# A change to a kernel

A Trainium2 kernel in raw Bass. Each change is traced through the code before it is run; then its result is given, and at the end why.

## The inputs

From the reference program:

~~~python
D_MODEL = 1024
BATCH = 1
SEQ = 512
DEPTH = 2
DEC_BATCH = 8
DEC_SEQ = 8
PAST_LEN = 2048
PAGE_SIZE = 128
N_MIXERS = 2
N_CONV = (DEPTH + 1) // 2
N_ATTN = DEPTH // 2
E_CONV = D_MODEL
CONV_WIDTH = 31
HEAD_DIM = 64
N_HEADS = D_MODEL // HEAD_DIM
E_ATTN = N_HEADS * HEAD_DIM
GROUPS = ((128, 1), (512, 4), (2048, 16))
N_GROUPS = len(GROUPS)
MAX_DIL = 16
Q_BLOCK = 128
ALPHA = (2.0 * DEPTH) ** 0.25
BETA = (8.0 * DEPTH) ** -0.25
LN_EPS = 1e-5
NEG_INF = -1e30
kernel_name = "gated_conformer_conv_dilated_swa_deepnorm_step"
_drawn_inputs = setup_inputs
def setup_inputs(seed: int = 0) -> dict:
    key = jax.random.key(seed)
    ks = jax.random.split(key, 20)
    f32 = jnp.float32
    nrm = lambda k, s: jax.random.normal(k, s, f32)
    kv_shape = lambda w: (N_ATTN, DEC_BATCH, min(w, PAST_LEN), 2, N_HEADS, HEAD_DIM)
    return {
        "x_prompt": nrm(ks[0], (BATCH, SEQ, D_MODEL)),
        "x_sample": nrm(ks[1], (DEC_BATCH, DEC_SEQ, D_MODEL)),
        "cache_kv_w128_d1": nrm(ks[2], kv_shape(GROUPS[0][0])),
        "cache_kv_w512_d4": nrm(ks[3], kv_shape(GROUPS[1][0])),
        "cache_kv_w2048_d16": nrm(ks[4], kv_shape(GROUPS[2][0])),
        "state_conv": 0.5 * nrm(ks[5], (N_CONV, DEC_BATCH, CONV_WIDTH - 1, E_CONV)),
        "conv_w_in": nrm(ks[6], (N_CONV, D_MODEL, 3 * E_CONV)) * D_MODEL ** -0.5,
        "conv_dw_w": nrm(ks[7], (N_CONV, CONV_WIDTH, E_CONV)) * CONV_WIDTH ** -0.5,
        "conv_dw_b": 0.02 * nrm(ks[8], (N_CONV, E_CONV)),
        "conv_ln_g": 1.0 + 0.02 * nrm(ks[9], (N_CONV, E_CONV)),
        "conv_ln_b": 0.02 * nrm(ks[10], (N_CONV, E_CONV)),
        "conv_w_out": nrm(ks[11], (N_CONV, E_CONV, D_MODEL)) * (E_CONV ** -0.5 * BETA),
        "attn_w_in": nrm(ks[12], (N_ATTN, D_MODEL, (3 * N_GROUPS + 1) * E_ATTN)) * D_MODEL ** -0.5,
        "attn_w_out": nrm(ks[13], (N_ATTN, E_ATTN, D_MODEL)) * (E_ATTN ** -0.5 * BETA),
        "norm_g": 1.0 + 0.02 * nrm(ks[14], (DEPTH, D_MODEL)),
        "norm_b": 0.02 * nrm(ks[15], (DEPTH, D_MODEL)),
    }
def setup_inputs(seed=0):
    import zlib
    import numpy as np
    out = dict(_drawn_inputs(seed))
    spreads = {}
    factors = {'conv_dw_b': 8.0, 'conv_ln_g': 8.0, 'conv_ln_b': 8.0}
    for name, (base, spread) in spreads.items():
        noise = np.random.default_rng([zlib.crc32(name.encode()), seed]).standard_normal(out[name].shape)
        drawn = base * np.exp(spread * noise) if base else spread * noise
        out[name] = __import__('jax').numpy.asarray(drawn.astype(out[name].dtype))
    for name, factor in factors.items():
        out[name] = (out[name] * factor).astype(out[name].dtype)
    return out
~~~

## The kernel

This version passes the check below. Parts that the changes do not touch are left out, as marked.

~~~python
from contextlib import ExitStack
import concourse.bass as bass
from concourse import mybir
import numpy as np
F32 = mybir.dt.float32
F32R = mybir.dt.float32r
ALU = mybir.AluOpType
ACT = mybir.ActivationFunctionType
P = 128
D = 1024
KC = D // P
SEQ = 512
NB = 8
NQ = 8
NS = NB * NQ
NT = NS + SEQ
NCL = 4
W = 31
HALO = W - 1
HD = 64
# ... lines 21 to 23 left out
HG = 4
TILES = 1 + 4 + 8
GROUP_OF = [0] + [1] * 4 + [2] * 8
FIRST_OF = (0, 1, 5)
# ... lines 28 to 36 left out
N_OUT0 = U_IN0
# ... lines 38 to 56 left out
SPLIT = NS + 2 * P
# ... lines 58 to 61 left out
IB = P // NCL
BW = 4 * P
KEY_AT = (P, 0, 0, 0)
HELD = 4
# ... lines 66 to 76 left out
END_Z = (6, 7, 0, 1, 2, 3)
# ... lines 78 to 82 left out
Z_AT = [CONV_UNITS.index(("z", j)) for j in range(KC)]
END_AT = Z_AT[END_Z[0]]
# ... lines 85 to 87 left out
AHEAD = 2
SLOTS = 6
VALUE_TAP = 10
def build(nc, d, o):
    with ExitStack() as ctx:
        def sb(name, shape, dt=F32, where=ctx):
            return where.enter_context(nc.sbuf_tensor(name, shape, dt))
        def sem(name):
            return ctx.enter_context(nc.semaphore(name))
        act_hi = sb("act_hi", [P, KC, NT], F32R)
        act_lo = sb("act_lo", [P, KC, NT], F32R)
        with ExitStack() as whole:
            res = sb("res", [P, KC, NT], where=whole)
# ... lines 101 to 105 left out
        ones = sb("ones", [P, P])
# ... lines 107 to 112 left out
        with ExitStack() as lay0:
            with ExitStack() as early:
                u_in = sb("u_in", [P, KC, UW], where=early)
                prod = sb("prod", [P, NS, W], where=early)
                bands = sb("bands", [P, 2, NCL, PACKS, IB], where=early)
                tap_rep = sb("tap_rep", [P, NCL, VR], where=early)
                odd_sum = sb("odd_sum", [P, 2, SEQ], where=early)
                ident32 = sb("ident32", [P, IB], where=early)
            mid_hi = sb("mid_hi", [P, KC, NT], F32R, where=lay0)
            mid_lo = sb("mid_lo", [P, KC, NT], F32R, where=lay0)
            neg_mean = sb("neg_mean", [P, NT], where=lay0)
            std = sb("std", [P, NT], where=lay0)
            rstd = sb("rstd", [P, NT], where=lay0)
            beyond = sb("beyond", [P, 1120], where=lay0)
            with ExitStack() as copied_u:
                u_rep = sb("u_rep", [P, NCL, UR], where=copied_u)
            zs = sb("zs", [P, KC, NT], where=lay0)
            sg = sb("sg", [P, 2, NT], where=lay0)
            sq = sb("sq", [P, 2, NT], where=lay0)
# ... lines 132 to 137 stand in the diff
            ys = sb("ys", [P, KC, NS], where=tail)
            ys_sq = sb("ys_sq", [P, KC, NS], where=tail)
            neg_mean1 = sb("neg_mean1", [P, SEQ], where=tail)
            std1 = sb("std1", [P, SEQ], where=tail)
            rstd1 = sb("rstd1", [P, SEQ], where=tail)
            sq1 = sb("sq1", [P, 2, SEQ], where=tail)
            x_all = sb("x_all", [P, SEQ], where=tail)
            y_norm = sb("y_norm", [P, 5, NS], where=tail)
        with ExitStack() as lay1:
            qT = sb("qT", [P, NG, SEQ], where=lay1)
# ... lines 148 to 150 left out
            zT = sb("zT", [P, SEQ], where=lay1)
            probs = sb("probs", [P, HELD, BW], where=lay1)
            probsT = sb("probsT", [P, 2, 4, NCL, NCL, IB], where=lay1)
# ... lines 154 to 171 left out
        pair = [ctx.enter_context(nc.psum_tensor(f"pair{x}", [P, 1024], F32)) for x in "ABCD"]
        A, B, C, DD = pair
# ... lines 174 to 194 left out
        conv = sem("conv")
        conv_done = sem("conv_done")
        conv_ready = sem("conv_ready")
        prod_done = sem("prod_done")
        sconv = sem("sconv")
        conv_shift_sum = sem("conv_shift_sum")
        conv_shift_ready = sem("conv_shift_ready")
        conv_sq = sem("conv_sq")
# ... lines 203 to 208 stand in the diff
        conv_cent = sem("conv_cent")
        conv_scaled = sem("conv_scaled")
        conv_act = sem("conv_act")
        gated = sem("gated")
        mid_hi_done = sem("mid_hi_done")
        mid_split = sem("mid_split")
        out_part = sem("out_part")
        out_done = sem("out_done")
# ... lines 217 to 313 left out
        def _(sp):
# ... lines 315 to 328 left out
            def store_u(j):
                sp.wait_ge(u_done, 2 * j + 2)
                sp.wait_ge(state_in, 16)
                sp.dma_start(o["conv_p"][:, j, :], u_in[:, j, SEQ:SEQ + HALO]).then_inc(u_stored, 16)
                sp.dma_start(o["conv_s"][:, j, :], u_in[:, j, US + NQ * NB:UW]).then_inc(u_stored, 16)
            def load_x(h):
                sp.dma_start(res[:, 2 * h:2 * h + 2, :], d["xT"][:, 2 * h:2 * h + 2, :]).then_inc(x_in[h], 16)
# ... lines 336 to 342 left out
            def load_masks():
                for c in range(NCL):
                    rows = slice(c * IB, (c + 1) * IB)
                    near = d["mask_p"][IB:2 * IB, c, 0:NCL * P].rearrange("p (c i) -> p c i", c=NCL)
                    for back in range(2):
                        sp.dma_start(mask_p[rows, back, :].rearrange("p (c i) -> p c i", c=NCL),
                                     near[:, :, back * IB:(back + 1) * IB]).then_inc(consts_in[2], 16)
# ... lines 350 to 452 left out
        def _(pe):
            def unit(n, s, src_hi, src_lo):
                pe.wait_ge(w_split, LAND + n + 1)
                for k in range(KC):
                    for q, (w, x) in enumerate(((w_hi, src_hi), (w_hi, src_lo), (w_lo, src_hi))):
                        first, last = k == 0 and q == 0, k == KC - 1 and q == 2
                        lhs = w[:, s, k * P:(k + 1) * P]
                        pe.matmul(tok(s, 0, SPLIT), lhs, x[:, k, 0:SPLIT], start=first, stop=last)
                        mm = pe.matmul(tok(s, SPLIT, NT), lhs, x[:, k, SPLIT:NT], start=first, stop=last)
                mm.then_inc(proj_done, 1)
            def product(out, p, k, q, hi, lo_):
                w = (hi_of(p), hi_of(p), lo_of(p))[q]
                x = (hi, lo_, hi)[q]
                first, last = k == 0 and q == 0, k == KC - 1 and q == 2
                lhs = w[:, k * P:(k + 1) * P]
                pe.matmul(tok(out, 0, SPLIT), lhs, x[:, k, 0:SPLIT], start=first, stop=last)
                return pe.matmul(tok(out, SPLIT, NT), lhs, x[:, k, SPLIT:NT], start=first, stop=last)
            def released(p):
# ... lines 471 to 473 left out
                elif kind == "value":
                    pe.wait_ge(u_done, 2 * j + 2)
                elif j in MIDS:
# ... lines 477 to 479 left out
            def conv_unit(p):
# ... lines 481 to 483 left out
                for k in range(KC):
                    if p == 0:
                        pe.wait_ge(x_split, k + 1)
                    for q in range(3):
                        mm = product(p % 2, p, k, q, act_hi, act_lo)
                mm.then_inc(proj_done, 1)
            def conv_taps(j):
                pe.wait_ge(bands_done, j + 1)
                pe.wait_ge(rep_in, 16 * NCL * (j + 1))
                if j:
                    pe.wait_ge(conv_done, j)
                for m in range(PACKS):
                    for g in range(NCL):
# ... lines 497 to 517 stand in the diff
                if j == 2:
                    pe.wait_ge(conv_done, 1)
                    pe.wait_ge(sconv, 2)
                    pe.matmul(C[:, 0:SEQ], ones[:, :], res[:, 0, NS:NT], start=True, stop=True)
                    pe.matmul(DD[:, 512:512 + NS], ones[:, :], res[:, 0, 0:NS], start=True, stop=True)\
                        .then_inc(conv_shift_sum, 1)
# ... lines 524 to 543 stand in the diff
            for k in range(KC):
                pe.wait_ge(mid_split, k + 1)
                for m in (2, 3, 0, 1) if k < KC - 1 else range(4):
                    if k == 0 and m < 2:
                        pe.wait_ge(silu_done, KC - 1 + m)
                    for q in range(3):
                        mm = product(m, N_OUT0 + m, k, q, mid_hi, mid_lo)
                    if k == KC - 1:
                        mm.then_inc(proj_done, 1)
            def out_sum_of(x, of, first, last):
                pe.matmul(tok(x, 0, SPLIT), ones[:, :], of[:, 0:SPLIT], start=first, stop=last)
                return pe.matmul(tok(x, SPLIT, NT), ones[:, :], of[:, SPLIT:NT], start=first, stop=last)
            for m in range(4, KC):
                pe.wait_ge(w_split, LAND + N_OUT0 + m + 1)
                pe.wait_ge(out_part, m - 3 if m < 6 else m - 1)
                for k in range(KC):
                    for q in range(3):
                        mm = product(m % 2, N_OUT0 + m, k, q, mid_hi, mid_lo)
                mm.then_inc(proj_done, 1)
                if m == 4:
                    pe.wait_ge(out_done, 1)
                    pe.wait_ge(out_part, 3)
                    out_sum_of(2, res[:, 0, :], True, True).then_inc(shift_sum, 1)
# ... lines 567 to 572 left out
            out_sum_of(2, res[:, KC - 1, :], False, True).then_inc(out_sum, 1)
            for k in (KC - 2, KC - 1):
                pe.wait_ge(out_sq, k + 1)
                mm = out_sum_of(3, sq[:, k % 2, :], False, k == KC - 1)
            mm.then_inc(out_sqsum, 1)
# ... lines 578 to 581 left out
            for ks in (*((k,) for k in range(KC - 2)), (KC - 2, KC - 1)):
                pe.wait_ge(y_split, ks[-1] + 1)
                for m in range(4):
                    for k in ks:
                        for q in range(3):
                            mm = product(m, N_IN1 + m, k, q, act_hi, act_lo)
                    if ks[-1] == KC - 1:
                        mm.then_inc(proj_done, 1)
            for i in (1, 3, 4, 5):
                pe.wait_ge(consts_in[i], 16)
            def tile_ready(hg, t):
                T = hg * TILES_HG + t
                pe.wait_ge(tile_in[T % RING], (T // RING + 1) * 16)
            def score_rows(t, S, cols, first, last, keys):
                for ch in range(2):
                    for b in range(4):
                        mm = pe.matmul(S[32 * b:32 * b + 32, cols],
# ... lines 599 to 601 left out
            def key_tiles(hg, bh, lo_, hi_):
                last = hg == HG - 1
                S = (A, C)[bh] if last else pair[2 + bh]
# ... lines 605 to 622 left out
            def turn_rows(hg, bh, T):
# ... lines 624 to 626 left out
                for g in range(NG):
                    mm = pe.transpose(T[0:NS, 512 + g * P:512 + (g + 1) * P],
                                      s_probs[:, bh, NG * P + g * NS:NG * P + (g + 1) * NS], ident[:, :])
                mm.then_inc(spt_done, 1)
            def value_tiles(hg, bh, lo_, hi_):
                last = hg == HG - 1
# ... lines 633 to 637 left out
                for t in range(lo_, hi_):
# ... lines 639 to 642 left out
                    for b in range(4):
                        mm = pe.matmul(C[32 * b:32 * b + 32, at:at + 2 * P], p_col[:, t, 32 * b:32 * b + 32],
                                       ring[:, (hg * TILES_HG + tt) % RING, b * 2 * P:(b + 1) * 2 * P],
                                       start=t == 0, stop=t == TILES - 1)
                    mm.then_inc(tile_used, 1)
# ... lines 648 to 651 left out
            def rows_to_columns(hg, bh):
# ... lines 653 to 656 left out
                for ch in range(2):
                    mm = pe.matmul(C[:, at + ch * 4 * NQ:at + (ch + 1) * 4 * NQ], o_own(bh)[:, ch * P:(ch + 1) * P],
                                   pick[:, :], start=True, stop=True)
                mm.then_inc(sot_done, 1)
            def turn_probs(chunk, b):
                for h in range(2):
                    u = 2 * b + h
                    T = turned_bank(b, h)
# ... lines 665 to 667 left out
                    for at in range(KEY_AT[b], BW, P):
                        mm = pe.transpose(T[:, at:at + P], probs[:, u % HELD, at:at + P], ident[:, :])
                    mm.then_inc(pt_done, 1)
# ... lines 671 to 677 left out
            def mix_classes(chunk):
                for g in range(1, NG):
                    for c in range(NCL):
                        for h in range(2):
                            mm = pe.matmul(DD[HD * h:HD * h + HD, c * P:(c + 1) * P], v_nat[:, g, c, HD * h:HD * h + HD],
                                           probsT[:, h, 1 + g, c, :, :].rearrange("p b i -> p (b i)"),
                                           start=False, stop=g == NG - 1 and c == NCL - 1, skip_group_check=True)
                mm.then_inc(o_done, 1)
# ... lines 686 to 692 left out
            def group(hg, first):
# ... lines 694 to 699 left out
                def scores(ch, b):
                    chunk = hg * 2 + ch
                    S = [score_bank(ch, b, h) for h in range(2)]
# ... lines 703 to 719 left out
                    for g in range(1, NG):
                        for c in range(NCL):
                            at = NS + c * P
                            for h in range(2):
                                mm = pe.matmul(S[h][c * IB:(c + 1) * IB, (1 + g) * P:(2 + g) * P],
# ... lines 725 to 794 left out
            def prompt_half(m, half):
# ... lines 796 to 800 left out
                for k in range(half * KC // 2, (half + 1) * KC // 2):
                    if m == 0:
                        pe.wait_ge(mid1_split[k % 2], k // 2 + 1)
                    for q, (w, x) in enumerate(((w_hi, mid1_hi[:, k, :]), (w_hi, mid1_lo(k)), (w_lo, mid1_hi[:, k, :]))):
                        mm = pe.matmul(unit_bank(m), w[:, s, k * P:(k + 1) * P], x,
                                       start=k == 0 and q == 0, stop=k == KC - 1 and q == 2)
                if half:
                    mm.then_inc(proj_done, 1)
            def sample_unit(m, ks):
                for k in ks:
# ... lines 811 to 814 left out
                    mm = pe.matmul(DD[:, m * NS:(m + 1) * NS], w, res[:, k, 0:NS], start=m == 0 and k == 0,
# ... lines 816 to 842 left out
            pe.matmul(DD[:, 512:512 + SEQ], ones[:, :], x_all[:, :], start=True, stop=True).then_inc(ln_sum, 1)
            for m in range(LAND + 1, KC):
                mm = sample_unit(m, (KC - 2, KC - 1))
            mm.then_inc(proj_done, 1)
            for k in range(KC):
                pe.wait_ge(ln_sq, k + 1)
                pe.matmul(A[:, 0:SEQ], ones[:, :], sq1[:, k % 2, :], start=k == 0, stop=k == KC - 1).then_inc(ln_sqsum, 1)
            pe.wait_ge(sample_out, 4)
            pe.matmul(A[:, 512:512 + NS], ones[:, :], y_norm[:, 0, :], start=True, stop=True).then_inc(ln_sum, 1)
            pe.wait_ge(sample_out, 8)
            pe.matmul(A[:, 512 + NS:512 + 2 * NS], ones[:, :], y_norm[:, 2, :], start=True, stop=True).then_inc(ln_sqsum, 1)
        @block.scalar
        def _(act):
            def split_hi(base, it, per, m):
# ... lines 857 to 860 left out
                act.activation(w_hi[:, m % 2, :], landing[:, m % LAND, :], ACT.Copy).then_inc(hi_done, 1)
            def hi0(p):
                act.wait_ge(w_landed[p % LAND], (p // LAND + 1) * 16)
                if p >= SLOTS:
                    act.wait_ge(proj_done, p - SLOTS + 1)
                act.activation(hi_of(p), landing[:, p % LAND, :], ACT.Copy).then_inc(hi_done, 1)
            hi0(0)
            for k in range(KC):
                if k % 2 == 0:
                    act.wait_ge(x_in[k // 2], 16)
                act.activation(act_hi[:, k, :], res[:, k, :], ACT.Copy).then_inc(x_hi, 1)
                if k == 3:
                    hi0(1)
            act.wait_ge(consts_in[0], 16)
            act.wait_ge(consts_in[1], 16)
            def sample_products(j, lo_, hi_):
                if lo_ == 0:
                    act.wait_ge(u_done, 2 * j + 2)
                    if j:
                        act.wait_ge(sconv, 2 * j - 1)
                    else:
                        act.wait_ge(state_in, 16)
                for w in range(lo_, hi_):
                    act.activation(prod[:, :, w], u_in[:, j, US + w * NB:US + w * NB + NS], ACT.Copy,
                                   scale=vec[:, j, w:w + 1]).then_inc(prod_done, 1)
            def conv_square(j):
                if j < 2:
                    act.wait_ge(conv_ready, j + 1)
# ... lines 889 to 895 stand in the diff
                act.activation(zs[:, j, :], tok(Z_AT[j] % 2), ACT.Copy).then_inc(z_done, 1)
            def load_table(func):
                act.activation(warm[:, :], vec[:, 0, V_EPS:V_EPS + 1], func)
            def z_silu(j):
                act.wait_ge(proj_done, Z_AT[j] + 1)
                act.activation(zs[:, j, :], tok(Z_AT[j] % 2), ACT.Silu).then_inc(silu_done, 1)
            for j in range(KC):
                hi0(GATE_AT[j] + AHEAD)
# ... lines 904 to 907 left out
                hi0(VALUE_AT[j] + AHEAD)
                if j == 2:
                    act.wait_ge(conv_shift_sum, 1)
                    act.activation(shift[:, NS:NT], C[:, 0:SEQ], ACT.Copy, scale=-1.0 / P).then_inc(conv_shift_ready, 1)
                    act.activation(shift[:, 0:NS], DD[:, 512:512 + NS], ACT.Copy, scale=-1.0 / P)\
                        .then_inc(conv_shift_ready, 1)
                elif j == 3:
                    conv_square(0)
                    conv_square(1)
                elif j > 3:
# ... lines 918 to 920 left out
                if j in MID_Z:
                    hi0(Z_AT[MID_Z[j]] + AHEAD)
                if j:
                    sample_products(j - 1, 20, W)
                if j in MID_Z:
                    z_out(MID_Z[j])
            load_table(ACT.Silu)
            hi0(END_AT + AHEAD)
            z_silu(END_Z[0])
# ... lines 930 to 937 stand in the diff
            conv_square(KC - 2)
            hi0(N_OUT0)
            hi0(N_OUT0 + 1)
            act.wait_ge(pe_added, KC)
# ... lines 942 to 959 stand in the diff
                    act.wait_ge(conv_scaled, k + 1)
                    if k >= 2:
# ... lines 962 to 967 stand in the diff
                if k > KC - 2:
                    hi0(N_OUT0 + 4 + k - (KC - 1))
            def out_square(m):
                act.wait_ge(out_cent, m + 1)
                if m >= 2:
                    act.wait_ge(sq_added, max(m - 2, 1))
                act.activation(sq[:, m % 2, :], res[:, m, :], ACT.Square).then_inc(out_sq, 1)
            hi0(N_OUT0 + 6)
            hi0(N_OUT0 + 7)
            hi0(N_IN1)
            hi0(N_IN1 + 1)
            act.wait_ge(shift_sum, 1)
            act.activation(shift[:, :], tok(2), ACT.Copy, scale=-1.0 / P).then_inc(shift_ready, 1)
            for m in range(6):
                out_square(m)
            hi0(N_IN1 + 2)
            out_square(6)
            hi0(N_IN1 + 3)
# ... lines 986 to 988 left out
            act.activation(neg_mean[:, :], tok(2), ACT.Copy, scale=-1.0 / D).then_inc(out_mean, 1)
            act.wait_ge(out_var, 2)
            act.activation(std[:, :], std[:, :], ACT.Sqrt, bias=vec[:, 0, V_EPS:V_EPS + 1]).then_inc(out_std, 1)
            for k in range(KC):
                act.wait_ge(out_scaled, k + 1)
                act.activation(act_hi[:, k, :], res[:, k, :], ACT.Identity, bias=vec[:, k, V_B0:V_B0 + 1],
                               scale=vec[:, k, V_G0:V_G0 + 1]).then_inc(y_hi, 1)
                act.activation(res[:, k, :], res[:, k, :], ACT.Identity, bias=vec[:, k, V_B0:V_B0 + 1],
                               scale=vec[:, k, V_G0:V_G0 + 1]).then_inc(y_ready, 1)
                if k in (3, 5):
                    hi0(N_IN1 + 4 + (k - 3) // 2)
            def exp_rows(hg, bh):
                act.wait_ge(ss_max, hg * 2 + bh + 1)
                act.activation(s_probs[:, bh, :], s_probs[:, bh, :], ACT.Exp, scale=-1.0,
                               bias=s_neg_top[:, bh:bh + 1], accum_out=s_total[:, bh:bh + 1]).then_inc(ss_exp, 1)
            def even_out(chunk, b):
                n = KEY_AT[b] // P
                act.wait_ge(pt_done, chunk * 8 + 2 * b + 1)
                act.activation(probsT[:, 0, n:, :, b, :],
                               turned_bank(b, 0)[:, n * P:].rearrange("p (k c i) -> p k c i", c=NCL, i=IB), ACT.Copy)\
                    .then_inc(pt_out[0], 1)
            def group(hg, first):
                for ch in range(2):
# ... lines 1012 to 1020 left out
                    for i in range(U_CH):
# ... lines 1022 to 1040 left out
                        elif kind == "q":
                            act.activation(qT[:, g, :].rearrange("p (b c i) -> p c b i", c=NCL, i=IB),
                                           tok(evac_pair(first, m), NS, NT).rearrange("p (c b i) -> p c b i", c=NCL, i=IB), ACT.Copy).then_inc(qkv_out, 1)
                        elif kind == "k":
                            act.wait_ge(k_stored[g], 16 + 16 * chunk)
                            act.activation(kT[:, g, :], tok(evac_pair(first, m)), ACT.Copy).then_inc(qkv_out, 1)
                        else:
# ... lines 1048 to 1053 left out
                            act.activation(vT[:, g % 2, :], tok(evac_pair(first, m)), ACT.Copy).then_inc(qkv_out, 1)
# ... lines 1055 to 1072 left out
            def mid1_high(k):
                act.activation(mid1_hi[:, k, :], res[:, k, NS:NT], ACT.Copy).then_inc(mid1_hi_done, 1)
# ... lines 1075 to 1090 left out
            act.activation(neg_mean1[:, :], DD[:, 512:512 + SEQ], ACT.Copy, scale=-1.0 / D).then_inc(ln_mean, 1)
# ... lines 1092 to 1097 left out
            act.activation(std1[:, :], A[:, 0:SEQ], ACT.Sqrt, scale=1.0 / D, bias=vec[:, 0, V_EPS:V_EPS + 1])\
                .then_inc(ln_std, 1)
            act.wait_ge(ln_sum, 2)
            act.activation(y_norm[:, 1, :], A[:, 512:512 + NS], ACT.Copy, scale=-1.0 / D).then_inc(sample_out, 1)
# ... lines 1102 to 1104 left out
            act.activation(y_norm[:, 3, :], A[:, 512 + NS:512 + 2 * NS], ACT.Sqrt, scale=1.0 / D,
                           bias=vec[:, 0, V_EPS:V_EPS + 1]).then_inc(sample_out, 1)
            for k in range(KC):
                act.wait_ge(ln_scaled, k + 1)
                act.activation(xs[:, k, :], xs[:, k, :], ACT.Identity, bias=vec[:, k, V_B1:V_B1 + 1],
                               scale=vec[:, k, V_G1:V_G1 + 1]).then_inc(ln_act, 1)
            act.wait_ge(sample_out, 11)
            for k in range(0, KC, 2):
                act.activation(ys[:, k, :], ys[:, k, :], ACT.Identity, bias=vec[:, k, V_B1:V_B1 + 1],
                               scale=vec[:, k, V_G1:V_G1 + 1]).then_inc(sample_out, 1)
        @block.gpsimd
        def _(pool):
            def lo(dst, src, hi):
                return pool.tensor_tensor(dst, src, hi.bitcast(F32), ALU.subtract)
            def split_lo(base, it, per, m):
                pool.wait_ge(hi_done, base + it * per + m + 1)
                lo(w_lo[:, m % 2, :], landing[:, m % LAND, :], w_hi[:, m % 2, :]).then_inc(w_split, 1)
            pool.sem_inc(w_split, LAND)
            pool.sem_inc(tile_used, RING)
            for s in (*k_stored, *v_stored):
# ... lines 1125 to 1130 stand in the diff
                if j >= 2:
                    pool.wait_ge(pe_added, j - 1)
                pool.tensor_tensor(bands[:, j % 2, :, :, :],
                                   tap_rep[:, :, NV * j:NV * j + PE_TAPS:SH].unsqueeze(3).to_broadcast([P, NCL, PACKS, IB]),
                                   ident32[:, :].unsqueeze(1).unsqueeze(1).to_broadcast([P, NCL, PACKS, IB]), ALU.mult)\
                    .then_inc(bands_done, 1)
            split_lo(N_IN1, 0, 0, 4)
            split_lo(N_IN1, 0, 0, 5)
            pool.wait_ge(y_hi, KC)
# ... lines 1140 to 1148 left out
            for k in range(0, KC, 2):
                pool.wait_ge(mid1_hi_done, k + 1)
                lo(mid1_lo(k), res[:, k, NS:NT], mid1_hi[:, k, :]).then_inc(mid1_split[0], 1)
# ... lines 1152 to 1154 left out
        def _(dve):
# ... lines 1156 to 1159 left out
            def lo(dst, src, hi):
                return dve.tensor_tensor(dst, src, hi.bitcast(F32), ALU.subtract)
            def lo0(p):
                dve.wait_ge(hi_done, p + 1)
                lo(lo_of(p), landing[:, p % LAND, :], hi_of(p)).then_inc(w_split, 1)
            def value(j):
# ... lines 1166 to 1168 left out
                dve.tensor_tensor(u_in[:, j, US + HALO * NB:UW], tok(s, 0, NS), sg[:, j % 2, 0:NS], ALU.mult)\
                    .then_inc(u_done, 1)
                dve.tensor_tensor(by_class(u_in[:, j, HALO:US]), of_class(tok(s, NS, NT)), of_class(sg[:, j % 2, NS:NT]),
                                  ALU.mult).then_inc(u_done, 1)
            def taps(j, lo_, hi_):
                if lo_ == 0:
                    dve.wait_ge(u_done, 2 * j + 2)
                for i in range(lo_, hi_):
                    w, q = PE_TAPS + i, j * DVE_TAPS + i
                    x, acc = u_in[:, j, w:w + SEQ], odd_sum[:, j % 2, :] if i % 2 else res[:, j, NS:NT]
                    if i == 1 or (i == 0 and j < 2):
                        dve.tensor_scalar(acc, x, vec[:, j, w:w + 1], None, ALU.mult).then_inc(conv, 1)
# ... lines 1181 to 1183 left out
                    dve.scalar_tensor_tensor(out=acc, in0=x, scalar=vec[:, j, w:w + 1], in1=acc if i else shift[:, NS:NT],
                                             op0=ALU.mult, op1=ALU.add).then_inc(conv, 1)
            def sample_taps(j):
                dve.wait_ge(prod_done, W * (j + 1))
                dve.tensor_reduce(res[:, j, 0:NS], prod[:, :, :], mybir.AxisListType.X, ALU.add).then_inc(sconv, 1)
                dve.wait_ge(sconv, 2 * j + 1)
                if j < 2:
                    dve.tensor_scalar(res[:, j, 0:NS], res[:, j, 0:NS], vec[:, j, V_DWB:V_DWB + 1], None, ALU.add)\
                        .then_inc(sconv, 1)
                else:
                    dve.scalar_tensor_tensor(out=res[:, j, 0:NS], in0=res[:, j, 0:NS], scalar=vec[:, j, V_DWB:V_DWB + 1],
                                             in1=shift[:, 0:NS], op0=ALU.add, op1=ALU.add).then_inc(sconv, 1)
            def merge(j):
                acc = res[:, j, NS:NT]
# ... lines 1198 to 1202 left out
                dve.tensor_tensor(acc, acc, C[:, 512:512 + SEQ], ALU.add).then_inc(conv_done, 1)
            lo0(0)
            for k in range(KC):
                dve.wait_ge(x_hi, k + 1)
                lo(act_lo[:, k, :], res[:, k, :], act_hi[:, k, :]).then_inc(x_split, 1)
                if k == 3:
                    lo0(1)
# ... lines 1210 to 1215 left out
            lo0(2)
            value(0)
            lo0(3)
            for j in range(KC):
                nxt = list(range(VALUE_AT[j] + 1, (VALUE_AT[j + 1] if j < KC - 1 else END_AT + 3) + 1))
                lo0(nxt[0] + AHEAD)
                taps(j, 0, 6)
                lo0(nxt[1] + AHEAD)
# ... lines 1224 to 1226 left out
                for p in nxt[2:]:
                    lo0(p + AHEAD)
                taps(j, VALUE_TAP, DVE_TAPS)
                sample_taps(j)
                merge(j)
                if j == 1:
                    dve.wait_ge(conv_shift_ready, 2)
                    for k in range(2):
# ... lines 1235 to 1250 stand in the diff
                dve.wait_ge(conv_cent, k + 1)
                dve.tensor_tensor(res[:, k, :], res[:, k, :], rstd[:, :], ALU.mult).then_inc(conv_scaled, 1)
            def gate(k):
                dve.wait_ge(conv_act, k + 1)
                dve.wait_ge(silu_done, SILU_AT[k])
                dve.tensor_tensor(res[:, k, 0:NS], sg[:, k % 2, 0:NS], zs[:, k, 0:NS], ALU.mult).then_inc(gated, 1)
                dve.tensor_tensor(of_class(res[:, k, NS:NT]), by_class(sg[:, k % 2, NS:NT]), of_class(zs[:, k, NS:NT]),
                                  ALU.mult).then_inc(gated, 1)
            def gate_low(k):
                dve.wait_ge(mid_hi_done, k + 1)
                lo(mid_lo[:, k, :], res[:, k, :], mid_hi[:, k, :]).then_inc(mid_split, 1)
            conv_center(0)
            lo0(N_OUT0 + 3)
            dve.wait_ge(conv_std, 1)
            dve.reciprocal(rstd[:, :], std[:, :]).then_inc(conv_rstd, 1)
# ... lines 1266 to 1277 left out
            def residual(m):
                dve.wait_ge(proj_done, N_OUT0 + m + 1)
                dve.scalar_tensor_tensor(out=res[:, m, :], in0=act_hi[:, m, :].bitcast(F32), scalar=ALPHA,
                                         in1=tok(m if m < 4 else m % 2), op0=ALU.mult, op1=ALU.add).then_inc(out_part, 1)
                dve.wait_ge(out_part, m + 1)
                dve.scalar_tensor_tensor(out=res[:, m, :], in0=act_lo[:, m, :].bitcast(F32), scalar=ALPHA, in1=res[:, m, :],
                                         op0=ALU.mult, op1=ALU.add).then_inc(out_done, 1)
            def shift_chunk(m):
                dve.wait_ge(out_done, m + 1)
                dve.tensor_tensor(res[:, m, :], res[:, m, :], shift[:, :], ALU.add).then_inc(out_cent, 1)
            def add_chunk(m):
# ... lines 1289 to 1291 left out
                dve.tensor_tensor(sg[:, 0, :], sg[:, 0, :] if m > 1 else res[:, 0, :], res[:, m, :], ALU.add)                    .then_inc(sum_added, 1)
            def add_square(m):
# ... lines 1294 to 1296 left out
                dve.tensor_tensor(sg[:, 1, :], sg[:, 1, :] if m > 1 else sq[:, 0, :], sq[:, m % 2, :], ALU.add)                    .then_inc(sq_added, 1)
# ... lines 1298 to 1331 left out
            def take_mean(k):
                dve.tensor_tensor(res[:, k, :], res[:, k, :], neg_mean[:, :], ALU.add).then_inc(off_mean, 1)
            def out_scale(k):
                dve.wait_ge(off_mean, k + 1)
                dve.tensor_tensor(res[:, k, :], res[:, k, :], rstd[:, :], ALU.mult).then_inc(out_scaled, 1)
            dve.wait_ge(out_mean, 1)
            dve.tensor_tensor(rstd[:, :], neg_mean[:, :], neg_mean[:, :], ALU.mult).then_inc(out_var, 1)
# ... lines 1339 to 1341 left out
            dve.scalar_tensor_tensor(out=std[:, :], in0=tok(3), scalar=1.0 / D, in1=rstd[:, :],
                                     op0=ALU.mult, op1=ALU.subtract).then_inc(out_var, 1)
            take_mean(1)
            dve.wait_ge(out_std, 1)
            dve.reciprocal(rstd[:, :], std[:, :]).then_inc(out_rstd, 1)
            dve.wait_ge(out_rstd, 1)
            out_scale(0)
            for k in range(KC):
# ... lines 1350 to 1355 left out
                lo(act_lo[:, k, :], res[:, k, :], act_hi[:, k, :]).then_inc(y_split, 1)
# ... lines 1357 to 1359 left out
            def q_fill(hg, bh, g):
# ... lines 1361 to 1364 left out
                for ch in range(2):
                    for half in range(2):
# ... lines 1367 to 1369 left out
                        last = dve.tensor_copy(to((0, TILES, TILES + 1)[g]), src)
                        tiles = (0, 4, 8)[g]
                        for r in range(tiles):
                            last = dve.tensor_copy(to(FIRST_OF[g] + r)[:, :, r::tiles], src[:, :, r::tiles])
                last.then_inc(q_rows, 1)
            def largest_rows(hg, bh):
                S = (A, C)[bh] if hg == HG - 1 else pair[2 + bh]
# ... lines 1377 to 1387 left out
            def p_fill(hg, bh, T, g):
# ... lines 1389 to 1393 left out
                if g == 0:
                    dve.tensor_copy(p_new(bh).rearrange("p g m -> p (g m)"), T[0:NS, 512:512 + NG * P])\
                        .then_inc(p_cols, 1)
                    last = dve.tensor_copy(p_col[:, 0, :], T[:, 0:P])
                tiles = (0, 4, 8)[g]
                for r in range(tiles):
                    last = dve.tensor_copy(rows(p_col[:, FIRST_OF[g] + r, :])[:, :, r::tiles],
# ... lines 1401 to 1631 left out
def kernel(**inputs):
# ... lines 1633 to 1646 left out
    chunks = lambda a: np.ascontiguousarray(a.reshape(a.shape[0], KC, P).transpose(2, 1, 0))
# ... lines 1648 to 1687 left out
~~~

## The check

Each version is built for the chip and then run in the instruction-level simulator with its race detector on. The run must end, and the outputs must be finite and agree with the reference within bounds. A version can fail by a data race, a semaphore race, a deadlock, NaN or inf, wrong values, a read of memory that it has not written, or a refusal by the build. The simulator fills memory that was never written with NaN and refuses most reads of bytes that still belong to an earlier tile.

## Change 1, to the kernel above

~~~diff
--- before.py
+++ after.py
@@ -132,6 +132,7 @@
             shift = sb("shift", [P, NT], where=lay0)
             w_hi_more = sb("w_hi_more", [P, SLOTS - 2, KC * P], F32R, where=lay0)
             w_lo_more = sb("w_lo_more", [P, SLOTS - 2, KC * P], F32R, where=lay0)
+            parts = sb("parts", [P, 2], where=lay0)
         with ExitStack() as tail:
             mid1_hi = sb("mid1_hi", [P, KC, SEQ], F32R, where=tail)
             xs = sb("xs", [P, KC, SEQ], where=tail)
@@ -203,6 +204,10 @@
         conv_sum = sem("conv_sum")
         conv_sqsum = sem("conv_sqsum")
         conv_mean = sem("conv_mean")
+        parts_made = sem("parts_made")
+        sums_out = sem("sums_out")
+        sq_sums_out = sem("sq_sums_out")
+        conv_sqmean = sem("conv_sqmean")
         conv_var = sem("conv_var")
         conv_std = sem("conv_std")
         conv_rstd = sem("conv_rstd")
@@ -497,21 +502,30 @@
                         mm = pe.matmul(C[g * IB:(g + 1) * IB, 512:512 + SEQ], bands[:, j % 2, g, m, :],
                                        u_rep[:, g, SH * m:SH * m + SEQ], start=m == 0, stop=m == PACKS - 1)
                 mm.then_inc(pe_added, 1)
-            def conv_sums(j):
-                first, last = j == 0, j == KC - 1
-                if j < 2:
-                    pe.wait_ge(conv_ready, j + 1)
+            def conv_sums(pair_):
+                first, last = pair_ == 0, pair_ == KC // 2 - 1
+                chunks = (2 * pair_, 2 * pair_ + 1)
+                if first:
+                    pe.wait_ge(conv_ready, 2)
                 else:
-                    pe.wait_ge(conv_done, j + 1)
-                    pe.wait_ge(sconv, 2 * j + 2)
-                pe.matmul(C[:, 0:SEQ], ones[:, :], res[:, j, NS:NT], start=first, stop=last)
-                mm = pe.matmul(DD[:, 512:512 + NS], ones[:, :], res[:, j, 0:NS], start=first, stop=last)
-                if last:
-                    mm.then_inc(conv_sum, 1)
-                pe.wait_ge(conv_sq, j + 1)
-                pe.matmul(DD[:, 0:SEQ], ones[:, :], sq[:, j % 2, NS:NT], start=first, stop=last)
-                pe.matmul(DD[:, 512 + NS:512 + 2 * NS], ones[:, :], sq[:, j % 2, 0:NS], start=False, stop=last,
-                          skip_group_check=True).then_inc(conv_sqsum, 1)
+                    pe.wait_ge(conv_done, 2 * pair_ + 2)
+                    pe.wait_ge(sconv, 4 * pair_ + 4)
+                pe.wait_ge(conv_sq, 2 * pair_ + 2)
+                streams = [x for j in chunks for x in (res[:, j, :], sq[:, j % 2, :])]
+                for t, x in enumerate(streams):
+                    pe.matmul(C[t * IB:(t + 1) * IB, 0:SEQ], ones[:, 0:IB], x[:, NS:NT], start=first, stop=last)
+                for t, x in enumerate(streams):
+                    mm = pe.matmul(DD[t * IB:(t + 1) * IB, 512:512 + NS], ones[:, 0:IB], x[:, 0:NS], start=first, stop=last)
+                mm.then_inc(conv_sqsum, 1)
+            def conv_moments():
+                pe.wait_ge(sums_out, 2)
+                pe.matmul(DD[:, 0:SEQ], ones[:, :], std[:, NS:NT], start=True, stop=True)
+                pe.matmul(DD[:, 512 + NS:512 + 2 * NS], ones[:, :], std[:, 0:NS], start=True, stop=True)\
+                    .then_inc(conv_sum, 1)
+                pe.wait_ge(sq_sums_out, 2)
+                pe.matmul(C[:, 0:SEQ], ones[:, :], shift[:, NS:NT], start=True, stop=True)
+                pe.matmul(DD[:, 512 + 2 * NS:512 + 3 * NS], ones[:, :], shift[:, 0:NS], start=True, stop=True)\
+                    .then_inc(conv_sqmean, 1)
             pe.wait_ge(made, 6)
             for j in range(KC):
                 conv_unit(GATE_AT[j])
@@ -524,20 +538,17 @@
                 conv_unit(VALUE_AT[j])
                 if j:
                     conv_taps(j - 1)
-                if j == 3:
-                    conv_sums(0)
-                    conv_sums(1)
-                elif j > 3:
-                    conv_sums(j - 2)
+                if j in (3, 5, 7):
+                    conv_sums((j - 3) // 2)
                 if j in MID_Z:
                     conv_unit(Z_AT[MID_Z[j]])
             for i, k in enumerate(END_Z):
                 conv_unit(Z_AT[k])
                 if i == 1:
                     conv_taps(KC - 1)
-                    conv_sums(KC - 2)
                 elif i == 3:
-                    conv_sums(KC - 1)
+                    conv_sums(KC // 2 - 1)
+                    conv_moments()
             for m in range(4):
                 pe.wait_ge(w_split, LAND + N_OUT0 + m + 1)
             pe.wait_ge(conv_var, 3)
@@ -889,7 +900,7 @@
                 else:
                     act.wait_ge(conv_done, j + 1)
                     act.wait_ge(sconv, 2 * j + 2)
-                    act.wait_ge(conv_sqsum, j - 1)
+                    act.wait_ge(conv_sqsum, j // 2)
                 act.activation(sq[:, j % 2, :], res[:, j, :], ACT.Square).then_inc(conv_sq, 1)
             def z_out(j):
                 act.wait_ge(proj_done, Z_AT[j] + 1)
@@ -930,8 +941,8 @@
             act.wait_ge(z_done, len(MIDS))
             for k in MIDS:
                 act.activation(zs[:, k, :], zs[:, k, :], ACT.Silu).then_inc(silu_done, 1)
+            hi0(END_AT + AHEAD + 1)
             sample_products(KC - 1, 0, W)
-            hi0(END_AT + AHEAD + 1)
             z_silu(END_Z[1])
             hi0(END_AT + AHEAD + 2)
             hi0(END_AT + AHEAD + 3)
@@ -942,18 +953,20 @@
             z_silu(END_Z[2])
             conv_square(KC - 1)
             z_silu(END_Z[3])
+            act.wait_ge(conv_sqsum, KC // 2)
+            act.wait_ge(parts_made, 5)
+            act.activation(std[:, NS:NT], C[:, 0:SEQ], ACT.Copy, scale=parts[:, 0:1]).then_inc(sums_out, 1)
+            act.activation(std[:, 0:NS], DD[:, 512:512 + NS], ACT.Copy, scale=parts[:, 0:1]).then_inc(sums_out, 1)
             hi0(N_OUT0 + 2)
             act.wait_ge(conv_sum, 1)
-            act.activation(neg_mean[:, NS:NT], C[:, 0:SEQ], ACT.Copy, scale=-1.0 / D).then_inc(conv_mean, 1)
+            act.activation(neg_mean[:, NS:NT], DD[:, 0:SEQ], ACT.Copy).then_inc(conv_mean, 1)
+            act.activation(neg_mean[:, 0:NS], DD[:, 512 + NS:512 + 2 * NS], ACT.Copy).then_inc(conv_mean, 1)
             load_table(ACT.Sqrt)
-            act.wait_ge(conv_sqsum, KC)
-            act.activation(neg_mean[:, 0:NS], DD[:, 512:512 + NS], ACT.Copy, scale=-1.0 / D).then_inc(conv_mean, 1)
             hi0(N_OUT0 + 3)
             act.wait_ge(conv_var, 3)
             act.activation(std[:, :], std[:, :], ACT.Sqrt, bias=vec[:, 0, V_EPS:V_EPS + 1]).then_inc(conv_std, 1)
             load_table(ACT.Silu)
             z_silu(END_Z[4])
-            z_silu(END_Z[5])
             act.wait_ge(u_stored, 16 * 2 * KC)
             for k in range(KC + 1):
                 if k < KC:
@@ -962,6 +975,8 @@
                         act.wait_ge(gated, 2 * (k - 1))
                     act.activation(sg[:, k % 2, :], res[:, k, :], ACT.Silu, bias=vec[:, k, V_LNB:V_LNB + 1],
                                    scale=vec[:, k, V_LNG:V_LNG + 1]).then_inc(conv_act, 1)
+                if k == 1:
+                    z_silu(END_Z[5])
                 if k:
                     act.wait_ge(gated, 2 * k)
                     act.activation(mid_hi[:, k - 1, :], res[:, k - 1, :], ACT.Copy).then_inc(mid_hi_done, 1)
@@ -1125,6 +1140,11 @@
                 pool.sem_inc(s, 16)
             pool.memset(ones[:, :], 1.0).then_inc(made, 1)
             pool.memset(u_in[:, :, 0:HALO], 0.0).then_inc(made, 5)
+            pool.memset(parts[:, :], 0.0).then_inc(parts_made, 1)
+            for t in range(4):
+                pool.wait_ge(parts_made, t + 1)
+                pool.memset(parts[t * IB:t * IB + 1, t % 2:t % 2 + 1], (-1.0 / D, 1.0 / D)[t % 2]).then_inc(parts_made, 1)
+            pool.wait_ge(parts_made, 5)
             pool.wait_ge(ident32_done, 1)
             pool.wait_ge(taps_in, 16 * NCL)
             for j in range(KC):
@@ -1235,16 +1255,21 @@
                         dve.wait_ge(conv_done, k + 1)
                         dve.wait_ge(sconv, 2 * k + 2)
                         dve.tensor_tensor(res[:, k, :], res[:, k, :], shift[:, :], ALU.add).then_inc(conv_ready, 1)
-            for m in range(3):
+            for m in range(2):
                 lo0(N_OUT0 + m)
+            dve.wait_ge(parts_made, 5)
+            dve.wait_ge(sums_out, 1)
+            dve.tensor_scalar(shift[:, NS:NT], C[:, 0:SEQ], parts[:, 1:2], None, ALU.mult).then_inc(sq_sums_out, 1)
+            dve.wait_ge(sums_out, 2)
+            dve.tensor_scalar(shift[:, 0:NS], DD[:, 512:512 + NS], parts[:, 1:2], None, ALU.mult).then_inc(sq_sums_out, 1)
+            lo0(N_OUT0 + 2)
             dve.wait_ge(conv_mean, 2)
             dve.tensor_tensor(rstd[:, :], neg_mean[:, :], neg_mean[:, :], ALU.mult).then_inc(conv_var, 1)
             dve.wait_ge(conv_var, 1)
-            dve.wait_ge(conv_sqsum, KC)
-            dve.scalar_tensor_tensor(out=std[:, NS:NT], in0=DD[:, 0:SEQ], scalar=1.0 / D, in1=rstd[:, NS:NT],
-                                     op0=ALU.mult, op1=ALU.subtract).then_inc(conv_var, 1)
-            dve.scalar_tensor_tensor(out=std[:, 0:NS], in0=DD[:, 512 + NS:512 + 2 * NS], scalar=1.0 / D, in1=rstd[:, 0:NS],
-                                     op0=ALU.mult, op1=ALU.subtract).then_inc(conv_var, 1)
+            dve.wait_ge(conv_sqmean, 1)
+            dve.tensor_tensor(std[:, NS:NT], C[:, 0:SEQ], rstd[:, NS:NT], ALU.subtract).then_inc(conv_var, 1)
+            dve.tensor_tensor(std[:, 0:NS], DD[:, 512 + 2 * NS:512 + 3 * NS], rstd[:, 0:NS], ALU.subtract)\
+                .then_inc(conv_var, 1)
             def conv_center(k):
                 dve.tensor_tensor(res[:, k, :], res[:, k, :], neg_mean[:, :], ALU.add).then_inc(conv_cent, 1)
             def conv_scale(k):
~~~

### Trace

1. The diff, hunk by hunk.
 - SBUF `parts` [P, 2] is added at the end of `lay0`.
 - Semaphores `parts_made`, `sums_out`, `sq_sums_out`, `conv_sqmean` are added.
 - PE: `conv_sums` takes a pair of chunks and puts four streams into four 32-row strips of C[0:512] and DD[512:576]. New `conv_moments` writes DD[0:512], DD[576:640], C[0:512], DD[640:704].
 - PE schedule: `conv_sums` at j = 3, 5, 7 and at i = 3, then `conv_moments`.
 - ACT: `conv_square` waits `conv_sqsum` at j // 2. `hi0(END_AT + AHEAD + 1)` moves ahead of the products. There are two scaled copies into `std`, and `neg_mean` now comes from DD. `z_silu(END_Z[5])` moves to k == 1.
 - Pool: memsets of `parts`.
 - DVE: two scaled copies into `shift`, variance from C and DD[640:704], and `lo0(N_OUT0 + 2)` later.

2. Does the pairwise count of `conv_sqsum` hang? Trip one: ACT at j = 3 squares chunks 0 and 1, PE waits `conv_sq` 2, and `conv_sqsum` becomes 1. Squares 2 and 3 wait for 1, and the second pair gives 2. Squares 4 and 5 wait for 2, and PE at j = 7 gives 3. Squares 6 and 7 wait for 3, and the last call gives 4. Buffer `sq[:, j % 2, :]` is rewritten only after its pair was summed. The exact place of `conv_square(j - 2)` for j > 3 is in omitted lines, but the old calls needed `conv_sq` 4 at j = 5 and 6 at j = 7, the same counts as now. No cycle appears.

3. End of the phase. PE after the unit for END_Z[3] waits `conv_sq` 8. ACT reaches `conv_square(KC - 1)` after `z_silu(END_Z[2])`, whose unit is already finished, so it arrives. ACT then waits `conv_sqsum` 4 and gives `sums_out` 2. DVE has passed `lo0(N_OUT0)` and `lo0(N_OUT0 + 1)`, whose `hi0` calls are before this on ACT, and gives `sq_sums_out` 2. PE continues. `lo0(N_OUT0 + 2)` follows on DVE, while ACT issues its `hi0` without waiting for DVE's new work. No deadlock.

4. Moved `hi0(END_AT + AHEAD + 1)`: it stays between the `hi0` calls for +0 and +2, so `hi_done` keeps its order. Its `proj_done` wait is met by earlier units. Moved `z_silu(END_Z[5])`: it is still the eighth `silu_done`. PE's wait for `KC - 1 + m`, at most 8, comes after `mid_split` 1, which needs the `mid_hi` copy issued right after this silu on ACT. At k = 1, ACT only needs `conv_scaled` 2 before it, with no `gated` wait since k < 2. `gate(0)` uses `SILU_AT`, not shown; its chunk is END_Z[2], already issued. Nothing circular is shown.

5. Values. Streams are t = 0: res even, 1: sq even, 2: res odd, 3: sq odd. `parts` holds -1/D at partitions 0 and 64 in column 0, and 1/D at 32 and 96 in column 1, zero elsewhere. Each strip's rows all hold the same sum, so an all-ones matmul over the scaled copy adds one row per odd or even part. That gives -mean and E[x²], and the variance subtracts mean squared. Arithmetic holds.

6. Accumulation flags. Strips start at 0, 32, 64, 96, one quadrant each. `start=first` clears a bank within the written quadrant (the Trainium skill, PSUM page), so the four strips do not clear each other. The DD bank 1 group is finished before `start=True` at DD[576:640], and cleared bits leave data intact. The output is fp32, and ACT's `scale` as a [P, 1] operand is already used with `vec`.

7. SBUF hazards. `std` shares bytes with the `early` tensors. ACT has waited `pe_added` KC, and via `conv_sqsum` 4 also `conv_done` 8 and `sconv` 16, so bands, taps and `odd_sum` are consumed. `shift` is overwritten by DVE after `sums_out`, which sits behind the same chain, so the last `sample_taps` read is complete. DVE rewrites `std` after `conv_sqmean`, which follows PE's reads of it. `parts` is written by Pool with a wait between each memset and read after `parts_made` 5. Four extra bytes pairs in SBUF; the total cannot be formed here.

8. Bank C0 readers. ACT reads C[0:512] and increments `sums_out` to 1. DVE waits for 1 and then reads it. PE rewrites C[0:512] only after `sq_sums_out` 2. All three are ordered.

9. Bank DD1 (columns 512 to 1023), first use. ACT reads DD[512:576] and makes `sums_out` 2. DVE: `dve.wait_ge(sums_out, 2)` then `tensor_scalar(shift[:, 0:NS], DD[:, 512:512 + NS], ...)`. PE: `pe.wait_ge(sums_out, 2)`, matmul to DD[0:512], then matmul to `DD[:, 512 + NS:512 + 2 * NS]`, and only afterwards `pe.wait_ge(sq_sums_out, 2)`. Does anything put DVE's read before PE's write of 576 to 639? PE has waited for ACT alone, and DVE never waits `conv_sum` before this read. Both sides hang on the same event. Columns differ but the bank and all four quadrants are the same. The PSUM page of the Trainium skill says a TensorE write and a VectorE read on one bank and quadrant collide even at disjoint columns, and must be guarded by semaphore. The intervening 512-column matmul is only delay, not order. This suspicion stays open: the pair is unordered.

10. DD1 again. After `conv_sum` 1, ACT copies DD[0:512] and then `DD[:, 512 + NS:512 + 2 * NS]`, raising `conv_mean`. PE meanwhile needs only `sq_sums_out` 2, writes C[0:512], then writes `DD[:, 512 + 2 * NS:512 + 3 * NS]`. PE never waits `conv_mean`. ACT's read of 576 to 639 and PE's write of 640 to 703 are a second unordered pair on one bank. Both streams run one roughly 512-column operation and then a short one, so they may well meet in time. The removed code had `act.wait_ge(conv_sqsum, KC)` before ACT's read of DD1, which kept PE's last write apart; that guard has gone.

11. Later reads: DVE reads DD[640:704] after `conv_mean` 2 and `conv_sqmean` 1, so it is ordered after ACT and PE. Output products into C and DD wait `conv_var` 3. These close.

12. Weighing: no hang, value or flag fault was found. PSUM bank conflicts remain, among them PE against DVE in DD1, then PE against ACT in DD1. Their byte ranges are disjoint, so only a check that works by bank reports them, and the check names bank conflicts. The forecast is a data race.

Verdict before the run: it fails with a data race (chance of passing: 20 in 100).

### Result

The version failed with a data race.

~~~text
PsumBankConflict: PSUM bank conflict (core 0): PE WRITE(pairD) and the earlier DVE READ(pairD) both use PSUM bank 7, partitions 0-31, and nothing orders them: the earlier instruction is DVE instruction #207 and engine PE is only synchronized with DVE instructions through #203.
Prior Instruction I-12560 : DVE TensorScalarPtr wait:S[sums_out]>=2 out=[dt.float32@shift_set:[[576, 128], [1, 64]]] in=[dt.float32@pairD_set+512:[[1024, 128], [1, 64]], dt.float32@parts_set+1:[[2, 128], [1, 1]]] op0=AluOpType.mult reverse0=False op1=AluOpType.bypass reverse1=False apply_transpose=False is_tensor_scalar_addr=False is_scalar_tensor_tensor=False is_tensor_tensor_scan=False negate_second_output=False  update:S[sq_sums_out]++1
Current Instruction I-2347 :  PE Matmult out=[dt.float32@pairD_set+576:[[1024, 128], [1, 64]]] in=[dt.float32@std_set:[[576, 128], [1, 64]], dt.float32@ones_set:[[128, 128], [1, 128]]] start_tensor_calc=True stop_tensor_calc=True tile_size=(128, 128) tile_position=(0, 0)  update:S[conv_sum]++1
~~~

## Trying a fix

Step 9 found this: the DVE read I-12560 of DD[512:576] and the PE write I-2347 of DD[576:640], both bank 7, wait only on `sums_out` 2. Step 10's pair in that bank is mended too. `conv_moments` must wait for both readers, `sq_sums_out` 2 and `conv_mean` 2, before its writes.

~~~diff
--- before.py
+++ after.py
@@ -521,8 +521,9 @@
                 pe.wait_ge(sums_out, 2)
                 pe.matmul(DD[:, 0:SEQ], ones[:, :], std[:, NS:NT], start=True, stop=True)
+                pe.wait_ge(sq_sums_out, 2)
                 pe.matmul(DD[:, 512 + NS:512 + 2 * NS], ones[:, :], std[:, 0:NS], start=True, stop=True)\
                     .then_inc(conv_sum, 1)
-                pe.wait_ge(sq_sums_out, 2)
                 pe.matmul(C[:, 0:SEQ], ones[:, :], shift[:, NS:NT], start=True, stop=True)
+                pe.wait_ge(conv_mean, 2)
                 pe.matmul(DD[:, 512 + 2 * NS:512 + 3 * NS], ones[:, :], shift[:, 0:NS], start=True, stop=True)\
                     .then_inc(conv_sqmean, 1)
~~~

DVE raises `sq_sums_out` without needing `conv_sum`, and ACT raises `conv_mean` 2 needing only `conv_sum` 1 and an earlier `hi0`, so neither wait closes a cycle. Every write to bank 7 then follows its earlier readers, and C[0:512] stays behind `sq_sums_out` 2. The remaining risk is a fault hidden by the first: the earlier write of `std` over `early` bytes, or the place of `parts` against left-out later tensors. A pass is likelier than not. Chance of passing: 79 in 100.

The patched version failed with a data race.

~~~text
RaceCondition: Single-core race (core 0)
WRITE(warm) without proper synchronization with prior op WRITE(warm) which is Activation instruction #315, but this WRITE is only synchronized with Activation instructions through #314.
Prior Instruction I-10977 : ACT Activation out=[dt.float32@warm_set:[[1, 128], [1, 1]]] in=[dt.float32@vec_sb_set+38:[[312, 128], [1, 1]], 0, 1, 0] func=ActivationFunctionType.Sqrt 
Current Instruction I-10983 : ACT Activation out=[dt.float32@warm_set:[[1, 128], [1, 1]]] in=[dt.float32@vec_sb_set+38:[[312, 128], [1, 1]], 0, 1, 0] func=ActivationFunctionType.Silu 
~~~

### A second try, on top of the first

The run reports no bank conflict now; a fault that it hid shows. Activation #315, I-10977, is `load_table(ACT.Sqrt)`, and I-10983 is the following `load_table(ACT.Silu)`; both write `warm`, and the second is synchronized only through #314. The change put the Sqrt load behind both `neg_mean` copies, so `conv_mean` 2 reports only the copy before it. ACT's wait for `conv_var` 3, the answer to that count through DVE, therefore proves nothing about the load. `hi0(N_OUT0 + 3)` raises `hi_done` later, but its printed consumer `lo0(N_OUT0 + 3)` follows `conv_center(0)`. In the old order the Sqrt load preceded the last `conv_mean` copy. The repair can put an awaited ACT increment behind the load: returning it between the two copies does so without a new semaphore.

~~~diff
--- before.py
+++ after.py
@@ -962,6 +962,6 @@
             act.wait_ge(conv_sum, 1)
             act.activation(neg_mean[:, NS:NT], DD[:, 0:SEQ], ACT.Copy).then_inc(conv_mean, 1)
+            load_table(ACT.Sqrt)
             act.activation(neg_mean[:, 0:NS], DD[:, 512 + NS:512 + 2 * NS], ACT.Copy).then_inc(conv_mean, 1)
-            load_table(ACT.Sqrt)
             hi0(N_OUT0 + 3)
             act.wait_ge(conv_var, 3)
~~~

The second `conv_mean` increment now follows the Sqrt load on ACT; DVE waits for it and answers with `conv_var` 3, which ACT awaits before the Silu load, so the two writes of `warm` are ordered as in the passing kernel. Counts stay the same and `load_table` waits for nothing, so no deadlock is added. What remains is a fault later in the run, in the moved `z_silu(END_Z[5])` or in the bytes of `parts`. Chance of passing: 85 in 100.

The patched version passed the check.

The pass confirms that the patched version has no race that the check finds; it was not run on a chip. The patch cures the fault, and each wait covers a reader shown in the code. The `pe.wait_ge(conv_mean, 2)` line was never tested alone. The first try asks for both counts before the writes; `conv_mean` 2 can be awaited only after the matmul that raises `conv_sum`, as its diff does, since an earlier wait would deadlock. No printed line reads `warm`, so for the second race the pass shows that its two writes are now ordered, not that a wrong value was cured. Given up: overlap of PE's two sample matmuls with DVE's and ACT's reads of that bank, and the change's later place for `load_table(ACT.Sqrt)`.

## Why change 1 failed

The deciding rule is on the Trainium skill's PSUM page: accesses by different engines must be semaphore-guarded by bank and quadrant, not by address. Before the change, ACT's wait for `conv_sqsum` at KC put PE's last write of the sums to that bank ahead of ACT's and DVE's reads of them.

The second rule: of the engine's own instructions, a semaphore count reports only those issued up to its increment, so the Sqrt load needed an awaited increment or an explicit drain behind it, and the last `conv_mean` copy gave it that increment before.

On a chip the first fault would do harm if the accesses met: `PSUM_COLLISION`, status 1004 and mostly wrong data for the reader, at disjoint columns too. Whether they meet in time was not run.

The trace in hindsight. The forecast was right, and step 9 decided it. Step 10's second pair also stands in the failing code, but no run reported it; the patched version orders it with the wait for `conv_mean` 2. Step 1 leaves out that `load_table(ACT.Sqrt)` moved behind both `neg_mean` copies, so the trace missed the race on `warm` that the first try uncovered. Step 12 says that the check names bank conflicts; the printed list of failures does not, and the run reported this one as a data race. Steps 2 and 4 rested partly on left-out lines (the place of `conv_square(j - 2)`, and `SILU_AT`), and step 7's overlap of `std` with the early tensors on layout not fully printed. The patched version keeps all three arrangements, which settles those doubts for the check only.

To carry over. When engines share a PSUM bank, list every read and write of it and find a wait that orders any two by different engines in the same quadrant, even when the columns are disjoint. Being released by the same semaphore value does not order two engines with each other. When an instruction without an increment moves, check which later awaited increment still reports it.
